# A change to a kernel

A Trainium2 kernel in raw Bass. Each change is traced through the code before it is run; then its result is given, and at the end why.

## The inputs

From the reference program:

~~~python
D_MODEL = 1024
BATCH = 1
SEQ = 256
DEPTH = 2
GRID_W = 64
CTX_LEN = 256
N_MIXERS = 4
Q_BLOCK = 128
ROPE_BASE = 10000.0
EPS = 1e-6
NEG_INF = -1e30
GQA_HEADS = 16
GQA_KV_HEADS = 4
GQA_HEAD_DIM = 64
MLA_HEADS = 16
MLA_NOPE_DIM = 64
MLA_ROPE_DIM = 32
MLA_V_DIM = 64
MLA_Q_LORA = 384
MLA_KV_LORA = 256
DIFF_HEADS = 8
DIFF_HEAD_DIM = 64
NA_HEADS = 16
NA_HEAD_DIM = 64
NA_ROWS = 8
NA_COLS = 16
NA_QROWS = Q_BLOCK // GRID_W
FFN_DIM = 2816
N_EVEN = (DEPTH + 1) // 2
N_ODD = DEPTH // 2
MIX_WIDTH = 1024
A_GROUPS = 4
A_GROUP_DIM = 128
A_WIDTH = A_GROUPS * A_GROUP_DIM
CHUNK = 128
SGU_LN_EPS = 1e-5
B_HEADS = 8
B_HEAD_DIM = 64
B_WIDTH = B_HEADS * B_HEAD_DIM
DECAY_LORA = 64
ICLR_LORA = 64
GATE_LORA = 128
B_IN = 3 * B_WIDTH + DECAY_LORA + ICLR_LORA + GATE_LORA
RWKV_GN_EPS = 64e-5
IN0 = 2 * A_WIDTH + B_IN
C_HEADS = 8
C_KV_HEADS = 2
C_GROUP = C_HEADS // C_KV_HEADS
C_HEAD_DIM = 64
C_WIDTH = C_HEADS * C_HEAD_DIM
KV_WIDTH = C_KV_HEADS * C_HEAD_DIM
N_BRANCH = 3
def setup_inputs(seed=0):
    out = dict(first_inputs(seed))
    for name, value in second_inputs(seed + 1).items():
        if name != "x":
            out[name + "_2"] = value
    return out
def setup_inputs(seed=0):
    import zlib
    import numpy as np
    out = dict(_drawn_inputs(seed))
    spreads = {}
    factors = {'norm1_g': 5.851,
     'gqa_q_norm_g': 8.0,
     'gqa_k_norm_g': 8.0,
     'mla_q_norm_g': 8.0,
     'mla_kv_norm_g': 8.0,
     'rwkv_w2_2': 4.327,
     'nsa_cmp_pos_k_2': 19.951,
     'moe_router_b_2': 3.997,
     'sgu_ln_b_2': 7.167,
     'rwkv_gn_b_2': 2.767}
    for name, (base, spread) in spreads.items():
        noise = np.random.default_rng([zlib.crc32(name.encode()), seed]).standard_normal(out[name].shape)
        drawn = base * np.exp(spread * noise) if base else spread * noise
        out[name] = jnp.asarray(drawn.astype(out[name].dtype))
    for name, factor in factors.items():
        out[name] = (out[name] * factor).astype(out[name].dtype)
    return out
~~~

## The kernel

This version passes the check below. Parts that the changes do not touch are left out, as marked.

~~~python
import math
from contextlib import ExitStack
import numpy as np
import concourse.bass as bass
from concourse import mybir
F32 = mybir.dt.float32
F32R = mybir.dt.float32r
ALU = mybir.AluOpType
ACT = mybir.ActivationFunctionType
AX = mybir.AxisListType.X
SQRT = "sqrt_and_others"
SLOT = 2048
# ... lines 13 to 27 left out
    def did(self, name, *events):
        self.n[name] = self.n.get(name, 0) + 1
        for ev in events:
            assert ev not in self.events, ev
            self.events[ev] = (name, self.n[name])
        return self.sem(name), 1
# ... lines 34 to 39 left out
    def at(self, *ev):
        if self.known is None:
            return None, 1
        return self.known[ev]
    def last(self, name):
        return name, self.n[name]
class Lane:
    def __init__(self, e, S):
        self.e, self.S, self.past = e, S, {}
    def wait_ge(self, name, v):
        if name is not None and self.past.get(name, 0) < v:
            self.e.wait_ge(self.S.sem(name), v)
            self.past[name] = v
# ... lines 53 to 60 left out
    def act(self, out, in_, func, **kw):
        return self.e.activation(out, in_, func, **kw)
    def stt(self, out, in0, s, in1, op0, op1):
        return self.e.scalar_tensor_tensor(out=out, in0=in0, scalar=s, in1=in1, op0=op0, op1=op1)
    def tt(self, out, in0, in1, op):
        return self.e.tensor_tensor(out, in0, in1, op)
    def ts(self, out, in0, s1, s2, op0, op1=None):
        if op1 is None:
            return self.e.tensor_scalar(out, in0, s1, None, op0)
        return self.e.tensor_scalar(out, in0, s1, s2, op0, op1)
    def cp(self, out, in_):
        return self.e.tensor_copy(out, in_)
    def recip(self, out, in_):
        return self.e.reciprocal(out, in_)
    def rmax(self, out, in_, negate=None):
        return self.e.tensor_reduce(out, in_, AX, ALU.max, negate=negate)
    def rsum(self, out, in_):
        return self.e.tensor_reduce(out, in_, AX, ALU.add)
    def memset(self, out, v):
        return self.e.memset(out, v)
    def scan(self, out, d0, d1):
        return self.e.tensor_tensor_scan(out, d0, d1, 0.0, ALU.mult, ALU.add)
# ... lines 83 to 88 left out
        self.chunk, self.unit, self.at, self.cn, self.ends = chunk, unit, at, cn, False
# ... lines 90 to 140 left out
        c, at, _, fill = self.units[u]
# ... lines 142 to 184 left out
    for half in range(2):
# ... lines 186 to 196 left out
        half = rot // 2
# ... lines 198 to 267 left out
        layer, m, half = JOBS[n][s // 2]
# ... lines 269 to 286 left out
    def ffn_up(names, idx, tiles, after=None):
# ... lines 288 to 323 left out
    for half in range(2):
# ... lines 325 to 340 left out
    for half in range(2):
# ... lines 342 to 419 left out
def col3(ap, n):
    return ap.rearrange("p (a o) -> p a o", o=1).broadcast_to([ap.shape[0], ap.shape[1], n])
# ... lines 422 to 438 left out
def program(nc, ctx, known):
    S = Signals(nc, ctx, known)
    did, at, landed, last = S.did, S.at, S.landed, S.last
# ... lines 442 to 458 left out
    R1, R2 = home("R1", 12288), home("R2", 12288)
# ... lines 460 to 462 left out
    SC, SCP, SM = sb("SC", 16), sb("SCP", 272)[:, :].rearrange("p (k n) -> p k n", n=34), sb("SM", 320)
# ... lines 464 to 497 left out
    ROOT, RT = SM[:, 32:40], SM[:, 40:48]
# ... lines 499 to 521 left out
    def bank(*label):
        return ps[known["bank", label] if known else 0]
# ... lines 524 to 574 left out
        both = N == 512
# ... lines 576 to 597 left out
        before = [i for i in range(k) if square_slot(n, i) == square_slot(n, k)]
# ... lines 599 to 602 left out
    def squares_pool(g, c):
# ... lines 604 to 606 left out
        for k in range(1, n["added"]):
# ... lines 608 to 610 left out
            g.tt(total, total, square_of(n, k), ALU.add).then_inc(*did("added", ("sa", c, k)))
# ... lines 612 to 615 left out
    def raw_high_act(a, c, k):
# ... lines 617 to 619 left out
        a.act(RAW[c][0][:, k, :], n["src"](k), ACT.Identity, scale=n["gain"](k, 0)).then_inc(*did("raw_hi", ("rh", c, k)))
# ... lines 621 to 642 left out
    def roots_dve(v, c):
        v.wait_ge(*at("rs", c))
        v.cp(RSB, bank("rs", c)[:, 0:256]).then_inc(*did("roots", ("rsb", c)))
# ... lines 646 to 667 left out
    def first_sums_dve(v):
        for q in range(1, 4):
            for i in (q - 1, q) if q == 1 else (q,):
                v.wait_ge(*at("sq4", i))
            v.tt(R1[:, 0:1024], R1[:, 0:1024], R1[:, 1024 * q:1024 * q + 1024], ALU.add).then_inc(*did("added_dve"))
            v.wait_ge(*last("added_dve"))
        v.tt(R1[:, 0:512], R1[:, 0:512], R1[:, 512:1024], ALU.add).then_inc(*did("added_dve", ("sq8",)))
# ... lines 675 to 700 left out
    def scale_dve(v, c, k, s):
# ... lines 702 to 705 left out
        if n["shift"] and not by_dve(c, k):
            v.tt(d, n["src"](k)[:, o:o + w], bank("rs", c)[:, o:o + w], ALU.mult).then_inc(*did("normed"))
            v.wait_ge(*last("normed"))
            v.ts(d, d, n["gain"](k, s), n["shift"](k, s), ALU.mult, ALU.add).then_inc(*did("normed", ("nx", c, k, s)))
# ... lines 710 to 712 left out
    def low_dve(v, c, k, s):
# ... lines 714 to 717 left out
        if n["shift"]:
            t = v.stt(HLO[:, k, z], n["dst"](k)[:, o:o + w], n["shift"](k, s), HHI[:, k, z], ALU.add, ALU.subtract)
# ... lines 720 to 795 left out
    def gains_dve(v):
# ... lines 797 to 800 left out
        v.ts(GF[:, 1:16:2], g, 1.0 / 1024, None, ALU.mult).then_inc(*did("start"))
# ... lines 802 to 878 left out
    def ada_out_dve(v, layer, m):
# ... lines 880 to 884 left out
        v.tt(o, bank("ada", layer, m)[:, 0:16].rearrange("p (j s) -> p j s", s=2), bias, ALU.add).then_inc(
            *did("mod", ("mod0", layer, m)))
        if m in (1, 4):
# ... lines 888 to 891 left out
            v.stt(go, o, 1.0, gb, ALU.add, ALU.mult).then_inc(*did("mod", ("mod", layer, m)))
# ... lines 893 to 921 left out
    def ada_job_dve(v, n):
# ... lines 923 to 925 left out
        for i, (layer, m, half) in enumerate(JOBS[n]):
            o = MOD[:, layer, 16 * m + 8 * half:16 * m + 8 * half + 8].rearrange("p (j s) -> p j s", s=2)
            adab = vcols["ada_b", (layer,)] + 8 * m + 4 * half
            t = v.tt(o, rows[:, :, 2 * i:2 * i + 2], col3(VEC[:, adab:adab + 4], 2), ALU.add)
        t.then_inc(*did("mod", ("mod0", n // 6, n % 6)))
        last_mod = ("mod0", n // 6, n % 6)
        for layer, m, half in JOBS[n]:
            if m in (1, 4):
# ... lines 934 to 937 left out
                v.stt(go, o, 1.0, col3(VEC[:, gb:gb + 4], 2), ALU.add, ALU.mult).then_inc(*did("mod", ("gains", layer, m, half)))
# ... lines 939 to 941 left out
    def ada_step_dve(v, j):
# ... lines 943 to 949 left out
        for kk in range(2):
# ... lines 951 to 956 left out
            for half in range(2):
# ... lines 958 to 962 left out
                if k == 0:
                    t = v.ts(a, w[:, sl], c, None, ALU.mult)
                else:
                    name_, value = last("ada_acc")
                    v.wait_ge(name_, value - 1)
                    t = v.stt(a, w[:, sl], c, a, ALU.mult, ALU.add)
# ... lines 969 to 976 left out
        for half in range(2):
# ... lines 978 to 986 left out
    def residual_dve(v, key, j, t0, N, gates, needs=()):
# ... lines 988 to 991 left out
        if gates is None:
            v.tt(x[:, j, t0:t0 + N], b[:, 0:N], x[:, j, t0:t0 + N], ALU.add).then_inc(*did("x", ("x", key, j)))
            return
        cols = gates(j)
        for i, (o, n, g) in enumerate(cols):
            t = v.stt(x[:, j, o:o + n], b[:, o - t0:o - t0 + n], g, x[:, j, o:o + n], ALU.mult, ALU.add)
# ... lines 998 to 1001 left out
    def out_pe(pe, key, st, N, X, needs, c, before=None, step=None):
# ... lines 1003 to 1032 left out
    def out_act(a, st, c, nxt, after=None):
# ... lines 1034 to 1047 left out
    class Ffn:
# ... lines 1049 to 1058 left out
        def up_act(self, a, j, half):
# ... lines 1060 to 1064 left out
            a.act(self.u(j, half), bank("up", self.key, j, half)[:, 0:self.N], ACT.Identity,
                  scale=V("ffn_conv_w", (self.layer, 1), c), bias=V("ffn_conv_b", (self.layer,), c)).then_inc(
                *did("conv_mid", ("mid", self.key, j, half)))
        def up_dve(self, v, j, half):
# ... lines 1069 to 1073 left out
            v.stt(u3[:, :, 1:256], p3[:, :, 0:255], V("ffn_conv_w", (self.layer, 0), c), u3[:, :, 1:256],
                  ALU.mult, ALU.add).then_inc(*did("conv_taps"))
            v.wait_ge(*last("conv_taps"))
            v.stt(u3[:, :, 0:255], p3[:, :, 1:256], V("ffn_conv_w", (self.layer, 2), c), u3[:, :, 0:255],
                  ALU.mult, ALU.add).then_inc(*did("conv_taps", ("tap", self.key, j, half)))
# ... lines 1079 to 1149 left out
        for half in range(2):
# ... lines 1151 to 1166 left out
        for half in range(2):
# ... lines 1168 to 1212 left out
    mx = SM[:, 0:32].rearrange("p (a n) -> p a n", n=8)
    class Attention:
        def __init__(self, key, heads, nk, items, q_ap, k_ap, v_ap, scale, PB, PT, out, parts, ready, values, own=None):
            self.key, self.nk, self.q, self.k, self.v = key, nk, q_ap, k_ap, v_ap
            self.scale, self.PB, self.PT, self.out, self.parts = scale, PB, PT, out, parts
# ... lines 1218 to 1220 left out
        def scores_pe(self, pe, i):
            pr, q0, nq, nk = self.items[i]
            bs = [take(pe, ("S", self.key, i, z), ("exp", self.key, i, z)) for z in range(2)]
# ... lines 1224 to 1230 left out
        def max_dve(self, v, i):
# ... lines 1232 to 1234 left out
            if i >= 2:
                v.wait_ge(*at("exp", self.key, i - 2, 1))
            for z in range(2):
                v.rmax(m[:, nq * z:nq * z + nq], rows3(bank("S", self.key, i, z)[:, :], 128 * nk), negate=True).then_inc(
                    *did("softmax"))
            v.wait_ge(*last("softmax"))
# ... lines 1241 to 1243 left out
            else:
                t = v.ts(m, m, self.scale, None, ALU.mult)
            t.then_inc(*did("softmax", ("max", self.key, i)))
# ... lines 1247 to 1249 left out
        def exp_act(self, a, i):
            pr, q0, nq, nk = self.items[i]
            m, sm = mx[:, i % 2, :], mx[:, 2 + i % 2, :]
# ... lines 1253 to 1255 left out
            for z in range(2):
                for q in range(nq):
                    c = nq * z + q
                    scale = self.own(q0 + q, slice(2 * pr + z, 2 * pr + z + 1)) if self.own else self.scale
                    t = a.act(self.p(i, z, q), bank("S", self.key, i, z)[:, 128 * nk * q:128 * nk * q + 128 * nk], ACT.Exp,
                              scale=scale, bias=m[:, c:c + 1], accum_out=sm[:, c:c + 1])
                t.then_inc(*did("exp", ("exp", self.key, i, z)))
        def normalise_dve(self, v, i):
            pr, q0, nq, nk = self.items[i]
            sm = mx[:, 2 + i % 2, :]
            v.wait_ge(*at("exp", self.key, i, 1))
            v.recip(sm[:, 4:4 + 2 * nq], sm[:, 0:2 * nq]).then_inc(*did("softmax"))
            v.wait_ge(*last("softmax"))
            for z in range(2):
                for q in range(nq):
                    t = v.ts(self.p(i, z, q), self.p(i, z, q), sm[:, 4 + nq * z + q:5 + nq * z + q], None, ALU.mult)
            t.then_inc(*did("softmax", ("weights", self.key, i)))
# ... lines 1273 to 1282 left out
        def copy(self, e, i, z):
# ... lines 1284 to 1287 left out
            t = e.act(d, s, ACT.Copy) if z else e.cp(d, s)
# ... lines 1289 to 1327 left out
    GK = SM[:, 48:64].rearrange("p (i n) -> p i n", n=4)
# ... lines 1329 to 1360 left out
        after = [[(gqa_sum_pe, 8), (gqa_sum_pe, 9), (gqa_sum_pe, 0), (gqa_sum_pe, 1), (gqa_rope_pe, 0), (gqa_rope_pe, 1)],
                 [(gqa_spread_pe, 8), (gqa_spread_pe, 9), (gqa_sum_pe, 2), (gqa_rope_pe, 2)],
                 [(gqa_rope_pe, 8), (gqa_rope_pe, 9), (gqa_sum_pe, 3), (gqa_rope_pe, 3)],
                 [(gqa_sum_pe, 4), (gqa_rope_pe, 4)], [(ada_turn_pe, 2), (gqa_sum_pe, 5), (gqa_rope_pe, 5)],
                 [(gqa_sum_pe, 6), (gqa_rope_pe, 6)]]
# ... lines 1366 to 1390 left out
    def gqa_act(a):
        def out(m):
# ... lines 1393 to 1395 left out
            a.act(g_dst(m), bank("gq", m)[:, :], ACT.Identity, scale=V("gqa_q_norm_g" if m < 8 else "gqa_k_norm_g", (0,))).then_inc(
# ... lines 1397 to 1425 left out
    def gqa_rope_dve(v, m):
# ... lines 1427 to 1432 left out
        v.tt(d, d, t, ALU.add).then_inc(*did("qk", ("gfin", m)))
    def gqa_dve(v):
# ... lines 1435 to 1454 left out
        for t4 in range(4):
            v.wait_ge(*at("gv", t4))
            v.cp(gVT[:, t4, :], bank("gv", t4)[:, 0:256]).then_inc(*did("v_copy", ("gvt", t4)))
            if t4 == 0:
# ... lines 1459 to 1462 left out
                v.ts(RQ, RQ, 0.125, None, ALU.mult).then_inc(*did("qk", ("rq",)))
# ... lines 1464 to 1537 left out
    def mla_rope_dve(v, j):
# ... lines 1539 to 1544 left out
        v.tt(d, d, t, ALU.add).then_inc(*did("qk", ("mrope", j)))
# ... lines 1546 to 1574 left out
        for half in range(2):
# ... lines 1576 to 1624 left out
        for half in range(2):
            hi_units(a, st.ahead[26 + half])
    def mla_dve(v):
# ... lines 1628 to 1630 left out
        for m in range(3):
            v.wait_ge(*at("mq_in", m))
            v.cp(mCQ[:, m, :], bank("mq_in", m)[:, 0:256]).then_inc(*did("latent", ("mcq", m)))
        for m in range(2):
            lo_units(v, st.ahead[4 + m])
            v.wait_ge(*at("mk_in", m))
            v.cp(mCK[:, m, :], bank("mk_in", m)[:, :]).then_inc(*did("latent", ("mck", m)))
        recip_dve(v, 3)
        v.wait_ge(*at("mk_in", 2))
        v.cp(mKR[0:32, :], bank("mk_in", 2)[96:128, :]).then_inc(*did("latent", ("mck", 2)))
# ... lines 1641 to 1663 left out
        for pr in range(8):
            lo_units(v, st.ahead[18 + pr])
            for hd in (2 * pr, 2 * pr + 1):
                t = v.cp(mK[64:96, hd, :], mKR[0:32, :])
        t.then_inc(*did("latent", ("mkrope",)))
        v.wait_ge(*at("mqr", 3))
        for half in range(2):
            lo_units(v, st.ahead[26 + half])
            for t4 in range(4):
                v.wait_ge(*at("mv_up", half, t4))
                v.cp(mVT[:, t4, 512 * half:512 * half + 512], bank("mv", half, t4)[:, :]).then_inc(
# ... lines 1675 to 1690 left out
    SNM, SRS, OMK, KRT = SM[:, 64:72], SM[:, 72:80], SM[:, 264:268], SM[:, 268:284]
    EC = SM[:, 112:116]
    MID = SM[:, 96:104].rearrange("p (f c) -> p f c", c=2)
    NMID = SM[:, 104:112].rearrange("p (f c) -> p f c", c=2)
    CE = -math.exp(-0.5)
# ... lines 1696 to 1812 left out
    def rwkv_in_act(a):
        def gate():
# ... lines 1815 to 1827 left out
            a.act(SRS, SRS, ACT.Sqrt, scale=1.0 / 128, bias=V("#1e-5", None)).then_inc(*did("root", ("sroot",)))
# ... lines 1829 to 1852 left out
        def keys():
# ... lines 1854 to 1858 left out
            for f in range(4):
                t = a.act(KH[:, f, :], AA[:, f, :], ACT.Identity, scale=V("rwkv_k_a_2", (0,), f), bias=OMK[:, f:f + 1])
# ... lines 1861 to 1863 left out
        def exponents():
            a.wait_ge(*at("ec0"))
            a.act(EC, EC, ACT.Exp, scale=CE).then_inc(*did("decay", ("ec",)))
            for f in range(4):
# ... lines 1868 to 1872 left out
                for c in range(2):
                    sl = slice(128 * c, 128 * c + 128)
                    a.act(EXS[f % 2][0][:, sl], LL[:, f, c, 0:128], ACT.Exp, scale=CE, bias=NMID[:, f, c:c + 1])
                    a.act(EXS[f % 2][1][:, sl], LL[:, f, c, 1:129], ACT.Exp, scale=CE, bias=NMID[:, f, c:c + 1])
                    t = a.act(EXS[f % 2][2][:, sl], LL[:, f, c, 1:129], ACT.Exp, scale=-CE, bias=MID[:, f, c:c + 1])
# ... lines 1878 to 1887 left out
    def rwkv_in_dve(v):
        v.ts(OMK, VEC[:, vcols["rwkv_k_a_2", (0,)]:vcols["rwkv_k_a_2", (0,)] + 4], -1.0, 1.0, ALU.mult, ALU.add).then_inc(
            *did("kk", ("omk",)))
        def gate():
            for c in range(2):
# ... lines 1893 to 1896 left out
                v.ts(m, m, -1.0 / 128, None, ALU.mult).then_inc(*did("centre", ("smean", c)))
# ... lines 1898 to 1902 left out
            for c in range(2):
                for g in range(4):
                    i = 4 * c + g
                    t = v.ts(sVN[c][:, g, :], sVN[c][:, g, :], SNM[:, i:i + 1], SRS[:, i:i + 1], ALU.add, ALU.mult)
# ... lines 1907 to 1914 left out
            v.tt(sTB, rows3(bank("stb")[:, :], 128), sBS, ALU.add).then_inc(*did("gate", ("stb",)))
            yield
            v.wait_ge(*at("stb"))
            for g in range(4):
                v.wait_ge(*at("sg", g))
                sc = SQ[:, g % 2, 0:256]
                v.stt(rows3(sc, 128), rows3(bank("sg", g)[:, 0:256], 128), V("sgu_ln_g_2", (0,), g), row3(sTB[:, g, :], 2),
                      ALU.mult, ALU.add).then_inc(*did("gate", ("sgb", g)))
# ... lines 1923 to 1925 left out
        def group(n, m):
# ... lines 1927 to 1929 left out
            v.stt(PBm[:, m, :], dif[n % 2], V("rwkv_mu_2", (0,), m), raw_t[n % 2][:, 1:257], ALU.mult, ALU.add).then_inc(
                *did("mixed", ("pm", m)))
        def low_rank():
# ... lines 1933 to 1941 left out
            for f in range(4):
                yield
                v.wait_ge(*at("g2", f))
                v.cp(G[:, f, :], bank("g2", f)[:, 0:256]).then_inc(*did("gate", ("low", "g2", f)))
        def keys():
            for f in range(4):
                v.wait_ge(*at("pm", 4 + f))
                v.ts(KK[:, f, :], KP(f), V("rwkv_k_k_2", (0,), f), None, ALU.mult).then_inc(*did("kk", ("kk", f)))
# ... lines 1950 to 1953 left out
            v.ts(KRT, KRT, 1e-12, None, ALU.max).then_inc(*did("kk"))
# ... lines 1955 to 1963 left out
        def exponents():
            v.wait_ge(*last("scan"))
            v.ts(MID, LL[:, :, :, 64], CE, None, ALU.mult)
            v.ts(NMID, LL[:, :, :, 64], -CE, None, ALU.mult).then_inc(*did("decay_mid", ("mid",)))
            v.tt(EC, LL[:, :, 0, 128], LL[:, :, 0, 64], ALU.subtract).then_inc(*did("decay_mid"))
            v.wait_ge(*last("decay_mid"))
            v.tt(EC, EC, LL[:, :, 1, 64], ALU.add).then_inc(*did("decay_mid", ("ec0",)))
# ... lines 1971 to 2110 left out
    def solve_act(a):
# ... lines 2112 to 2119 left out
        for c in range(2):
# ... lines 2121 to 2140 left out
            for g in range(2):
                a.wait_ge(*at("lz", c, 6, g))
                a.act(MZF[0:64, 4 * g:4 * g + 4, 64:128], rows3(bank("lz", c, 6, g)[0:64, 0:256], 64), ACT.Copy, scale=-1.0).then_inc(
# ... lines 2144 to 2154 left out
            a.act(NU, bank("nu", c)[:, :], ACT.Copy, scale=-1.0).then_inc(*did("rhs", ("nu", c)))
    def solve_dve(v):
# ... lines 2157 to 2186 left out
        for c in range(2):
# ... lines 2188 to 2210 left out
            v.cp(Y[:, :, lo_of(c):lo_of(c) + 128], rows3(bank("y", c)[:, :], 128)).then_inc(*did("grams", ("y", c)))
            if c == 0:
# ... lines 2213 to 2217 left out
                for hd in range(8):
                    f, o = hd // 2, 64 * (hd % 2)
                    t = v.ts(M0[o:o + 64, hd, :], b[o:o + 64, 64 * f:64 * f + 64], EC[o:o + 64, f:f + 1], None, ALU.mult)
# ... lines 2221 to 2241 left out
    OS = SM[:, 284:300].rearrange("p (c n) -> p c n", c=2)
# ... lines 2243 to 2250 left out
    def centre_dve(v, c):
        y = Y[:, :, of_chunk(c)]
        v.wait_ge(*at("om", c))
        v.stt(y, rows3(bank("om", c)[:, :], 128), -1.0 / 64, y, ALU.mult, ALU.add).then_inc(*did("outs", ("oc", c)))
# ... lines 2255 to 2283 left out
    def gate_out_dve(v, c):
        v.wait_ge(*at("on", c))
        for f in range(4):
            y = Y[:, f, of_chunk(c)]
            t = v.stt(y, y, V("rwkv_gn_b_2", (0,), f), BO[:, f, of_chunk(c)], ALU.add, ALU.add)
# ... lines 2289 to 2426 left out
    KS, KW = rows3(R1[:, 2048:2560], 256), rows3(R1[:, 2560:3072], 256)
    KC, VC, KST, KWT = (R1[:, 3072 + 256 * i:3328 + 256 * i] for i in range(4))
# ... lines 2429 to 2434 left out
    KCM, VCM = R1[:, 10896:10926], R1[:, 10928:11056]
    TP = [R1[:, 11056 + 256 * i:11312 + 256 * i] for i in range(2)]
    HP, SEL = R1[:, 11568:12080].rearrange("p (i n) -> p i n", i=2), CR[:, 1088:1120]
    GL = SM[:, 120:168]
    GV = GL.rearrange("p (q n) -> p q n", q=2)
    nperm, ncos, nsin = CR[:, 0:128], CR[:, 128:384], CR[:, 384:640]
    FEAT = [KC, VC, KST, KWT] + [QN[:, j, :] for j in range(4)]
    ROT = [(2, KST, KST), (3, KWT, KWT)] + [(4 + j, QN[:, j, :], QR[:, j, :]) for j in range(4)]
# ... lines 2443 to 2490 left out
    def compress_out_pe(pe):
        pe.wait_ge(*at("hc"))
        for i in range(2):
            b = take(pe, ("z2", i), ("cm", i))
            for g in range(2 if i else 1):
                for m in range(2):
# ... lines 2497 to 2502 left out
                    end = m == 1 and g == i
                    ev = (closes(p) if g == i else ()) + ((("z2", i),) if end else ())
                    if ev:
                        t.then_inc(*did("group", *ev))
    def conv_pe(pe):
        for j in range(4):
            if j == 3:
                nsa_scores_pe(pe, 0)
            for q in range(3):
                project_group(pe, L["conv"], 3 * j + q, ("cv", j, q), ("cvc", j, q), 256, hx(256, 256), normed(9))
                g = 3 * j + q
                if g < 6:
                    nsa_rot_pe(pe, g)
                if g < 4:
                    compress_pe(pe, g // 2, g % 2)
                if g == 4:
                    compress_turn_pe(pe)
                if g == 5:
                    compress_out_pe(pe)
                if g == 9:
                    nsa_scores_pe(pe, 1)
    def nsa_in_act(a):
        st = L["o_in"]
        for i in range(8):
            if i:
                hi_units(a, st.ahead[i])
            if i < 4:
                continue
            a.wait_ge(*at("np", i))
            a.act(FEAT[i], bank("np", i)[:, 0:256], ACT.Copy).then_inc(*did("features", ("feat", i)))
        hi_units(a, st.ahead[8])
        a.wait_ge(*at("d_cr", "nsa"))
        a.act(IDR, ident, ACT.Copy).then_inc(*did("masks"))
        a.act(MASKS[:, 0:128], CR[:, 640:768], ACT.Copy).then_inc(*did("masks"))
        a.act(MASKS[:, 128:256], CR[:, 640:768], ACT.Copy).then_inc(*did("masks"))
        a.act(MASKS[:, 256:286], CR[:, 1024:1054], ACT.Copy).then_inc(*did("masks"))
        a.act(MASKS[:, 288:544], CR[:, 768:1024], ACT.Copy).then_inc(*did("masks"))
        a.act(MASKS[:, 544:800], CR[:, 768:1024], ACT.Copy).then_inc(*did("masks", ("masks",)))
        for c in range(2):
            a.wait_ge(*at("nt", c))
            a.act(VST[:, :, c, :], bank("nt", c)[:, 0:256].rearrange("p (i n) -> p i n", i=2), ACT.Copy).then_inc(
                *did("features"))
            a.act(GL[:, 24 * c:24 * c + 24], bank("nt", c)[:, 256:280], ACT.Sigmoid).then_inc(*did("features", ("tok_n", c)))
    def compress_act(a, i):
        a.wait_ge(*at("z1", i))
        a.act(HP[:, i, :], bank("z1", i)[:, 0:256], ACT.Copy).then_inc(*did("gelu", ("hp", i)))
    def compress_gelu_act(a):
        a.wait_ge(*at("zt"))
        a.act(HC, bank("zt")[:, 0:128].rearrange("p (i m n) -> p i m n", i=2, m=2), ACT.Gelu_apprx_tanh).then_inc(
            *did("gelu", ("hc",)))
    def conv_act(a):
        for j in range(4):
            for q in range(3):
                hi_units(a, L["conv"].ahead[3 * j + q])
                a.wait_ge(*at("cv", j, q))
                a.act(PARTS3[q][:, j, :], bank("cv", j, q)[:, 0:256], ACT.Copy).then_inc(*did("features", ("cvc", j, q)))
                if (j, q) in ((0, 1), (1, 0)):
                    compress_act(a, j)
                if (j, q) == (1, 1):
                    compress_gelu_act(a)
                if (j, q) == (3, 0):
                    nsa_exp_act(a, 0)
            a.wait_ge(*at("cvout", j))
            a.act(HHI[:, 4 + j, 0:256], h[:, 4 + j, 0:256], ACT.Copy).then_inc(*did("h_hi", ("oh", 4 + j)))
    def nsa_in_dve(v):
        st = L["o_in"]
        for i in range(4):
            late_dve(v, 9, i, FEAT[i], ("np", i))
        for i in range(4, 8):
            lo_units(v, st.ahead[i])
        lo_units(v, st.ahead[8])
        compress_dve(v)
    def nsa_rot_dve(v, i):
        f, src, dst = ROT[i]
        v.wait_ge(*at("nrot", i))
        v.tt(TP[i % 2], bank("nr", i)[:, 0:256], nsin, ALU.mult).then_inc(*did("qk", ("nsin", i)))
        v.tt(dst, src, ncos, ALU.mult).then_inc(*did("qk"))
        v.wait_ge(*last("qk"))
        v.tt(dst, dst, TP[i % 2], ALU.add).then_inc(*did("qk", ("nrope", i)))
    def nsa_keys_dve(v):
# ... lines 2583 to 2590 stand in the diff
            v.memset(ZP[i][:, :, 30:32], 0.0)
        for i, src in enumerate((KC, VC)):
            v.wait_ge(*at("late", 9, i))
            for g in range(2):
                v.cp(Z2[i][0:64, g, :], src[64 * g:64 * g + 64, :])
                t = v.cp(Z2[i][64:128, g, 0:255], src[64 * g:64 * g + 64, 1:256])
            t.then_inc(*did("windows"))
            v.wait_ge(*last("windows"))
            pos = vcols[("nsa_cmp_pos_k_2", "nsa_cmp_pos_v_2")[i], (0,)]
            for g in range(2):
                for j in range(0, 16, 8):
                    z = Z2[i][:, g, :].rearrange("p (n j t) -> p j n t", j=8, t=2)[:, :, j // 8:j // 8 + 15, 0]
                    t = v.tt(ZP[i][:, j:j + 8, 15 * g:15 * g + 15], z, col3(VEC[:, pos + j:pos + j + 8], 15), ALU.add)
# ... lines 2604 to 2610 stand in the diff
        v.memset(ZC[:, :, 0:2], 0.0).then_inc(*did("short_conv"))
        for j in range(4):
            if j == 2:
                compress_out_dve(v)
            for q in range(3):
                lo_units(v, L["conv"].ahead[3 * j + q])
                if j < 2:
                    nsa_rot_dve(v, 3 * j + q)
            if j == 1:
                nsa_keys_dve(v)
            if j == 3:
                nsa_max_dve(v, 0)
                nsa_normalise_dve(v, 0)
            o = h[:, 4 + j, 0:256]
            v.wait_ge(*at("cvc", j, 2))
            v.tt(ZC[:, j, 2:258], CG[:, j, :], HD[:, j, :], ALU.mult).then_inc(*did("short_conv"))
            v.wait_ge(*last("short_conv"))
            v.ts(o, ZC[:, j, 2:258], V("conv_w_2", (0, 2), j), None, ALU.mult).then_inc(*did("short_conv"))
            v.wait_ge(*last("short_conv"))
            v.stt(o, ZC[:, j, 1:257], V("conv_w_2", (0, 1), j), o, ALU.mult, ALU.add).then_inc(*did("short_conv"))
            v.wait_ge(*last("short_conv"))
            v.stt(o, ZC[:, j, 0:256], V("conv_w_2", (0, 0), j), o, ALU.mult, ALU.add).then_inc(*did("short_conv"))
            v.wait_ge(*last("short_conv"))
            v.tt(o, o, BG[:, j, :], ALU.mult).then_inc(*did("short_conv", ("cvout", j)))
    def conv_pool(g):
        for j in range(4):
            g.wait_ge(*at("oh", 4 + j))
            g.tt(HLO[:, 4 + j, 0:256], h[:, 4 + j, 0:256], HHI[:, 4 + j, 0:256], ALU.subtract).then_inc(
# ... lines 2639 to 2647 stand in the diff
        pr, tile = i // 2, i % 2
        n = 128 + 128 * tile
        if i == 0:
            for ev in (("nkd",), ("tok_n", 1), ("cm", 0), ("cm", 1), ("masks",)):
                pe.wait_ge(*at(*ev))
        pe.wait_ge(*at("nrope", 2 + pr))
        bs = [take(pe, ("nS", i, z), ("nexpz", i, z)) for z in range(2)]
        for z in range(2):
            pe.mm(bs[z][:, 0:512] if tile else bs[z][:, 0:286], IDR, MASKS[:, 288:800] if tile else MASKS[:, 0:286],
                  True, False)
        for br in range(2):
            for z in range(2):
                o = 64 * z
                t = pe.mm(bs[z][:, n * br:n * br + n], QR[o:o + 64, pr, 128 * tile:128 * tile + 128],
                          NK[br][o:o + 64, pr // 2, 0:n], False, tile == 1 and br == 1)
        if tile == 0:
            for q in range(2):
                for z in range(2):
                    o, g = 64 * z, pr // 2
                    t = pe.mm(bs[z][:, 256 + 15 * q:271 + 15 * q], QN[o:o + 64, pr, 128 * q:128 * q + 128],
                              KCM[o:o + 64, 15 * g:15 * g + 15], False, q == 1)
# ... lines 2669 to 2708 stand in the diff
            v.tt(zb3(cm, 30), zb3(cm, 30), row3(CR[:, 1056:1086], 2), ALU.mult).then_inc(*did("softmax"))
            v.wait_ge(*last("softmax"))
            v.rsum(sm[:, 4:8], zb3(cm, 15)).then_inc(*did("softmax"))
            v.wait_ge(*last("softmax"))
            v.ts(sm[:, 4:8], sm[:, 4:8], 1e-30, None, ALU.max).then_inc(*did("softmax"))
            v.wait_ge(*last("softmax"))
        w = 4 if tile else 8
        v.recip(sm[:, 8:8 + w], sm[:, 0:w]).then_inc(*did("softmax"))
        v.wait_ge(*last("softmax"))
        gates = GV[:, tile, 6 * pr:6 * pr + 6].rearrange("p (z c) -> p z c", c=3)[:, :, 1:3]
        t = v.tt(zb3(sm[:, 8:12], 2), zb3(sm[:, 8:12], 2), gates, ALU.mult)
        if tile == 0:
            gates = GV[:, :, 6 * pr:6 * pr + 6].rearrange("p q (z c) -> p z q c", c=3)[:, :, :, 0]
            t = v.tt(zb3(sm[:, 12:16], 2), zb3(sm[:, 12:16], 2), gates, ALU.mult)
        t.then_inc(*did("softmax"))
        v.wait_ge(*last("softmax"))
        if tile == 0:
            v.tt(zb3(cm, 15), zb3(cm, 15), col3(sm[:, 12:16], 15), ALU.mult)
# ... lines 2727 to 2733 stand in the diff
            for c in range(4):
                if tile == 0 and half:
                    t = pe.transpose(b[0:15, 128 * c:128 * c + 128], pb[:, 512 + 15 * c:527 + 15 * c], ident)
                else:
                    o = 512 * half + 128 * c
                    t = pe.transpose(b[:, 128 * c:128 * c + 128], pb[:, o:o + 128], ident)
            t.then_inc(*did("turned", ("nturned", i, half)))
    def nsa_copy(e, i, half):
        rows = slice(0, 15) if half and i % 2 == 0 else slice(0, 128)
        e.wait_ge(*at("nturned", i, half))
        if i >= 2:
            e.wait_ge(*at("npv", i - 2))
        d, s = nPT[i % 2][rows, 512 * half:512 * half + 512], bank("nT", i, half)[rows, :]
        t = e.act(d, s, ACT.Copy) if half else e.cp(d, s)
        t.then_inc(*did("turned_act" if half else "turned_dve", ("npt", i, half)))
    nO = [None]
    def nsa_values_pe(pe, i):
        pr, tile = i // 2, i % 2
        g, pt = pr // 2, nPT[tile]
        if tile == 0:
            nO[0] = take(pe, ("nO", pr), ("nout", pr))
            keep(bank_of["nO", pr])
        for half in range(2):
            pe.wait_ge(*at("npt", i, half))
        if tile == 0:
            for z in range(2):
                pe.mm(nO[0][64 * z:64 * z + 64, 0:256], VCM[0:15, 64 * g:64 * g + 64], pt[0:15, 512 + 256 * z:768 + 256 * z],
                      True, False)
        for br in range(2):
            for kt in range(1 + tile):
                for z in range(2):
                    o = 512 * z + 256 * br + 128 * kt if tile else 256 * z + 128 * br
                    t = pe.mm(nO[0][64 * z:64 * z + 64, 128 * tile:128 * tile + 128], VS[br][:, kt, 64 * g:64 * g + 64],
                              pt[:, o:o + 128], False, (tile, br, kt) == (1, 1, 1))
        t.then_inc(*did("values", ("npv", i)))
        if tile:
            give(bank_of["nO", pr])
    def nsa_out_act(a, pr):
        a.wait_ge(*at("npv", 2 * pr + 1))
        a.act(h[:, pr, 0:256], bank("nO", pr)[:, 0:256], ACT.Copy).then_inc(*did("att_out", ("nout", pr)))
        a.wait_ge(*at("nout", pr))
        a.act(HHI[:, pr, 0:256], h[:, pr, 0:256], ACT.Copy).then_inc(*did("h_hi", ("oh", pr)))
    def nsa_pe(pe):
        for i in range(1, 10):
            if i < 7:
                nsa_scores_pe(pe, i + 1)
            if 1 <= i <= 8:
                nsa_turn_pe(pe, i - 1)
            if i >= 2:
                nsa_values_pe(pe, i - 2)
    def nsa_act(a):
        for i in range(11):
            if 1 <= i < 8:
                nsa_exp_act(a, i)
            if 2 <= i < 6:
                hi_units(a, L["o_out"].first[i - 2:i - 1])
            if 2 <= i < 10:
                nsa_copy(a, i - 2, 1)
            if i >= 4 and i % 2 == 0:
                nsa_out_act(a, i // 2 - 2)
    def nsa_dve(v):
        for i in range(1, 10):
            if i < 8:
                nsa_max_dve(v, i)
            if 2 <= i <= 8:
                nsa_normalise_dve(v, i - 1)
            if i >= 2:
                nsa_copy(v, i - 2, 0)
    def nsa_pool(g):
        lo_units_pool(g, L["o_out"].first)
        for f in range(4):
            g.wait_ge(*at("oh", f))
            g.tt(HLO[:, f, 0:256], h[:, f, 0:256], HHI[:, f, 0:256], ALU.subtract).then_inc(
                *did("h_lo_pool", ("ol", f)))
    def o_done(k):
        return [("ol", k)]
    W4 = R2[:, 9216:9600]
    lg, gg, mk, pos = (rows3(W4[:, 16 * i:16 * i + 16], 8) for i in range(4))
    oh1, oh2, tmp = (rows3(W4[:, 64 + 16 * i:80 + 16 * i], 8) for i in range(3))
    rm, RB = W4[:, 112:124], W4[:, 128:136]
    order8 = row3(CR[:, 384:392], 2)
    before, SEL8 = CR[:, 256:384], CR[:, 392:400]
# ... lines 2816 to 2847 left out
    def router_act(a):
# ... lines 2849 to 2856 left out
        a.act(rm[:, 2:4], rm[:, 2:4], ACT.Exp).then_inc(*did("exp", ("gap_exp",)))
    def router_dve(v):
# ... lines 2859 to 2861 left out
        def top(src, oh, mcol):
            step(v.rmax, mcol, src)
            step(v.tt, oh, src, col3(mcol, 8), ALU.is_equal)
            step(v.tt, oh, oh, order8, ALU.mult)
            step(v.rmax, rm[:, 6:8], oh)
            step(v.tt, oh, oh, col3(rm[:, 6:8], 8), ALU.is_equal)
# ... lines 2868 to 2870 left out
        v.tt(lg, rows3(bank("router")[:, 0:16], 8), row3(RB, 2), ALU.add).then_inc(*did("route", ("logits",)))
        v.wait_ge(*last("route"))
        top(lg, oh1, rm[:, 0:2])
        step(v.stt, tmp, oh1, -1e30, lg, ALU.mult, ALU.add)
        top(tmp, oh2, rm[:, 2:4])
        v.tt(mk, oh1, oh2, ALU.add).then_inc(*did("route", ("two",)))
# ... lines 2877 to 2879 left out
        step(v.cp, pos, rows3(bank("place")[:, 0:16], 8))
# ... lines 2881 to 2883 left out
        step(v.rmax, rm[:, 8:9], bank("place")[:, 16:24])
        v.cp(FLAG[:, :], rm[:, 8:9]).then_inc(*did("flag", ("flag",), ("flag0",)))
    def tokens_low(v, c):
        for half in range(2):
# ... lines 2888 to 2891 left out
    def gates_dve(v):
# ... lines 2893 to 2896 left out
        step(v.ts, rm[:, 4:6], rm[:, 2:4], 1.0, None, ALU.add)
        step(v.recip, rm[:, 4:6], rm[:, 4:6])
        step(v.tt, rm[:, 2:4], rm[:, 2:4], rm[:, 4:6], ALU.mult)
        step(v.tt, oh1, oh1, col3(rm[:, 4:6], 8), ALU.mult)
        step(v.tt, oh2, oh2, col3(rm[:, 2:4], 8), ALU.mult)
        v.tt(gg, oh1, oh2, ALU.add).then_inc(*did("route", ("gates",)))
        v.wait_ge(*at("gates_hi"))
        v.tt(GGP[1], gg, GGP[0], ALU.subtract).then_inc(*did("route", ("weights",)))
    GP = R2[:, 7680:7688]
    def of_pair(e):
        return slice(128 * (e % 2), 128 * (e % 2) + 128)
    def places_dve(v, r, e):
        if e >= 2:
            v.wait_ge(*at("placed", r, e // 2 - 1))
        for c in range(2):
            t = v.ts(PPR[:, c, of_pair(e)], CR[:, CAP * r:CAP * r + 128], pos[:, c, e:e + 1], mk[:, c, e:e + 1],
# ... lines 2913 to 3019 left out
    def experts_act(a, r):
# ... lines 3021 to 3060 left out
        def down(e):
            if e == 7:
                turn(7, 2)
            for half in range(2):
# ... lines 3065 to 3069 left out
                a.act(YSP[0][:, e % 2, 512 * half:512 * half + 512], bank("mdown", r, e, half)[:, :], ACT.Copy,
                      scale=GP[:, e:e + 1]).then_inc(*did("y_out", ("yhi", r, e, half)))
        experts(up, nothing, gather, down)
    def experts_dve(v, r):
# ... lines 3074 to 3076 left out
        def gather(p):
# ... lines 3078 to 3082 left out
            for kk in range(4):
                v.wait_ge(*at("gxlo", r, p, kk))
                v.cp(XSP[1][:, 2 * kk:2 * kk + 2, :], rows3(bank("gxlo", r, p, kk)[:, :], 256)).then_inc(
# ... lines 3086 to 3116 left out
        def scatter(n):
            for q in range(4):
# ... lines 3119 to 3122 left out
                v.tt(xx, rows3(bank("sc", r, n, q)[:, :], 256), xx, ALU.add).then_inc(*did("x", ("sx", r, n, q)))
# ... lines 3124 to 3297 left out
    def vector(v):
# ... lines 3299 to 3301 left out
        v.cp(SCP[:, :, 2:4], rows3(SC, 2)).then_inc(*did("start", ("scp",)))
# ... lines 3303 to 3426 left out
    for n, at, fills in F.pieces:
# ... lines 3428 to 3460 left out
~~~

## The check

Each version is built for the chip and then run in the instruction-level simulator with its race detector on. The run must end, and the outputs must be finite and agree with the reference within bounds. A version can fail by a data race, a semaphore race, a deadlock, NaN or inf, wrong values, a read of memory that it has not written, or a refusal by the build. The simulator fills memory that was never written with NaN and refuses most reads of bytes that still belong to an earlier tile.

## Change 1, to the kernel above

~~~diff
--- before.py
+++ after.py
@@ -2583,8 +2583,8 @@
         v.wait_ge(*at("nrope", 1))
         for g in range(2):
             for half in range(2):
-                v.cp(KS[64 * half:64 * half + 64, g, :], KST[64 * g:64 * g + 64, :])
-                t = v.cp(KW[64 * half:64 * half + 64, g, :], KWT[64 * g:64 * g + 64, :])
+                v.ts(KS[64 * half:64 * half + 64, g, :], KST[64 * g:64 * g + 64, :], 0.125, None, ALU.mult)
+                t = v.ts(KW[64 * half:64 * half + 64, g, :], KWT[64 * g:64 * g + 64, :], 0.125, None, ALU.mult)
         t.then_inc(*did("qk", ("nkd",)))
     def compress_dve(v):
         for i in range(2):
@@ -2604,7 +2604,7 @@
             t.then_inc(*did("windows", ("zp", i)))
     def compress_out_dve(v):
         v.wait_ge(*at("z2", 0))
-        v.cp(KCM, bank("z2", 0)[:, 0:30]).then_inc(*did("windows", ("cm", 0)))
+        v.ts(KCM, bank("z2", 0)[:, 0:30], 0.125, None, ALU.mult).then_inc(*did("windows", ("cm", 0)))
         v.wait_ge(*at("z2", 1))
         v.cp(VCM[0:15, :], bank("z2", 1)[0:15, 0:128]).then_inc(*did("windows", ("cm", 1)))
     def conv_dve(v):
@@ -2639,9 +2639,9 @@
                 *did("h_lo_pool", ("ol", 4 + j)))
     IDR = over("IDR", "R2", 4096, 128, F32R)[:, :]
     MASKS = over("MASKS", "R2", 4224, 800, F32R)[:, :]
-    nPB = [R2[:, 0:576], R2[:, 576:1600]]
+    nPB = [R2[:, 0:576], R2[:, 576:1600], R2[:, 5024:5600], R2[:, 5600:6624]]
     nPT = [R2[:, 1600:2624], R2[:, 2624:3648]]
-    NK, NST = (KS, KW), SM[:, 168:232].rearrange("p (a n) -> p a n", a=4)
+    NK, NST = (KS, KW), SM[:, 168:296].rearrange("p (a n) -> p a n", a=8)
     def zb3(ap, n):
         return ap.rearrange("p (z n) -> p z n", n=n)
     def nsa_scores_pe(pe, i):
@@ -2669,40 +2669,39 @@
         t.then_inc(*did("scores", ("nscores", i)))
     def nsa_max_dve(v, i):
         tile = i % 2
-        m, n = NST[:, tile, :], 128 + 128 * tile
+        m, pb, n = NST[:, i % 4, :], nPB[i % 4], 128 + 128 * tile
         v.wait_ge(*at("nscores", i))
-        if i >= 2:
-            v.wait_ge(*at("nexp", i - 2))
-            v.wait_ge(*at("nturned", i - 2, 1))
-        for z in range(2):
-            t = v.rmax(m[:, 2 * z:2 * z + 2], zb3(bank("nS", i, z)[:, 0:2 * n], n), negate=True)
-            if tile == 0:
-                t = v.rmax(m[:, 4 + 2 * z:6 + 2 * z], zb3(bank("nS", i, z)[:, 256:286], 15), negate=True)
-        t.then_inc(*did("softmax"))
-        v.wait_ge(*last("softmax"))
-        t = v.ts(m[:, 0:4], m[:, 0:4], 0.125, None, ALU.mult)
+        if i >= 4:
+            v.wait_ge(*at("nexp", i - 4))
+            v.wait_ge(*at("nturned", i - 4, 1))
         if tile == 0:
             for z in range(2):
-                t = v.tt(zb3(nPB[0][:, 512 + 30 * z:542 + 30 * z], 15), zb3(bank("nS", i, z)[:, 256:286], 15),
-                         col3(m[:, 4 + 2 * z:6 + 2 * z], 15), ALU.add)
-        t.then_inc(*did("softmax", ("nmax", i)))
+                t = v.rmax(m[:, 4 + 2 * z:6 + 2 * z], zb3(bank("nS", i, z)[:, 256:286], 15), negate=True)
+            t.then_inc(*did("softmax", ("nshort", i)))
+        v.rmax(m[:, 0:2], zb3(bank("nS", i, 0)[:, 0:2 * n], n), negate=True)
+        if tile == 0:
+            v.wait_ge(*at("nshort", i))
+            for z in range(2):
+                v.tt(zb3(pb[:, 512 + 30 * z:542 + 30 * z], 15), zb3(bank("nS", i, z)[:, 256:286], 15),
+                     col3(m[:, 4 + 2 * z:6 + 2 * z], 15), ALU.add)
+        v.rmax(m[:, 2:4], zb3(bank("nS", i, 1)[:, 0:2 * n], n), negate=True).then_inc(*did("softmax", ("nmax", i)))
     def nsa_exp_act(a, i):
         tile = i % 2
-        m, sm, n = NST[:, tile, :], NST[:, 2 + tile, :], 128 + 128 * tile
+        m, sm, pb, n = NST[:, i % 4, :], NST[:, 4 + i % 4, :], nPB[i % 4], 128 + 128 * tile
         a.wait_ge(*at("nmax", i))
         for z in range(2):
             for br in range(2):
                 c = 2 * z + br
-                t = a.act(nPB[tile][:, n * c:n * c + n], bank("nS", i, z)[:, n * br:n * br + n], ACT.Exp, scale=0.125,
+                t = a.act(pb[:, n * c:n * c + n], bank("nS", i, z)[:, n * br:n * br + n], ACT.Exp,
                           bias=m[:, c:c + 1], accum_out=sm[:, c:c + 1])
             t.then_inc(*did("exp", ("nexpz", i, z)))
         if tile == 0:
-            a.act(nPB[0][:, 512:572], nPB[0][:, 512:572], ACT.Exp, scale=0.125).then_inc(*did("exp", ("nexp", i)))
+            a.act(pb[:, 512:572], pb[:, 512:572], ACT.Exp).then_inc(*did("exp", ("nexp", i)))
         else:
             S.events["nexp", i] = S.events["nexpz", i, 1]
     def nsa_normalise_dve(v, i):
         pr, tile = i // 2, i % 2
-        sm, pb, n = NST[:, 2 + tile, :], nPB[tile], 128 + 128 * tile
+        sm, pb, n = NST[:, 4 + i % 4, :], nPB[i % 4], 128 + 128 * tile
         cm = pb[:, 512:572]
         v.wait_ge(*at("nexp", i))
         if tile == 0:
@@ -2727,7 +2726,7 @@
         z = zb3(pb[:, 0:4 * n], n)
         v.tt(z, z, col3(sm[:, 8:12], n), ALU.mult).then_inc(*did("softmax", ("nweights", i)))
     def nsa_turn_pe(pe, i):
-        tile, pb = i % 2, nPB[i % 2]
+        tile, pb = i % 2, nPB[i % 4]
         pe.wait_ge(*at("nweights", i))
         for half in range(2):
             b = take(pe, ("nT", i, half), ("npt", i, half))
~~~

### Trace

1. Hunks in order.
- H1 `nsa_keys_dve`: the copies into `KS`, `KW` become `v.ts(..., 0.125, mult)`; same views, same `("nkd",)`.
- H2 `compress_out_dve`: `KCM` is scaled by 0.125 out of bank `("z2", 0)`; same `("cm", 0)`.
- H3: `nPB` gains `R2[:, 5024:5600]` and `R2[:, 5600:6624]`; `NST` grows from `SM[:, 168:232]` (4 rows of 16) to `SM[:, 168:296]` (8 rows of 16).
- H4 `nsa_max_dve`: slots by `i % 4`, waits move to `i - 4`, the 0.125 multiply goes, new event `("nshort", i)`, instruction order changes.
- H5 `nsa_exp_act`: `m`, `sm`, `pb` by `i % 4`; both `scale=0.125` go.
- H6 `nsa_normalise_dve`: `sm` row `4 + i % 4`, `pb` by `i % 4`.
- H7 `nsa_turn_pe`: `pb = nPB[i % 4]`.

2. Scale (H1, H2, H5). Are all scores scaled exactly once? `nsa_scores_pe` uses `NK[br]` (`KS`, `KW`) and `KCM`, all three now times 0.125, a power of two and exact. Long branches: old exp(0.125·s − 0.125·max), new exp(s' − max') with s' = 0.125·s, equal. Short branch: old exp(0.125·(s − max)), new exp(s' − max'), equal. The mask from `IDR`×`MASKS` is no longer scaled, so it weighs 8 times more against the scores. In the long branches a masked entry was suppressed and remains so. In a fully masked short row the entries stay finite after the max is subtracted, and the multiply by `CR[:, 1056:1086]` with the `1e-30` floor follows. The mask constant is left out. `VCM` and `VS` are unscaled values. The operands are legal: one PSUM input and an SBUF output on VectorE, and single-input instructions for the keys.

3. New `nPB` bytes (H3). `R2` has 12288 columns. `IDR` takes 4096..4224 and `MASKS` 4224..5024, so slot 2 starts exactly at the end of `MASKS`. Slot 2 holds 576 columns, and tile 0 needs 4·128 + 60 = 572. Slot 3 holds 1024 = 4·256 for tile 1. Parity matches, since `i % 4` in {0, 2} is tile 0. `nPT` (1600..3648), `GP` (7680) and `W4` (9216) lie clear. Other users of `R2[:, 5024:6624]` in this phase would be in lines left out.

4. New `NST` bytes. 128 columns over `a=8` give n = 16, ending at 296 of 320. Rows 0..3 are 168..232, and rows 4..7 are 232..248, 248..264, 264..280, 280..296. Rows 6 and 7 alias `OMK` (264:268), `KRT` (268:284) and `OS` (284:300), which belong to the RWKV part. Can they be live? Row 6 is first written by the accumulator output of `nsa_exp_act(2)`. That follows `("nmax", 2)` and `("nscores", 2)`, from projections of a normed `x` (`normed(9)`, `late_dve(v, 9, ...)`). `OMK` is read by ScalarE in `rwkv_in_act` and written by VectorE. The RWKV outputs reach `x` through semaphore-signalled residuals before that norm. The accesses to `OS` are left out. `GL` ends at 168 and is untouched.

5. Writers before first reads. `m[:, 4:8]` is written by the short `rmax`, and `m[:, 0:2]`, `m[:, 2:4]` by the long ones. `sm[:, 0:4]` is written by `accum_out`, `sm[:, 4:8]` by `rsum`, and `sm[:, 8:8 + w]` by `recip`. `pb[:, 0:4n]` comes from the exps and `pb[:, 512:572]` from the two adds. On tile 0 the transposes read up to column 527 + 45 = 572. Each read has a writer under the same view for every slot.

6. Order inside `nsa_max_dve`, tile 0. The short maxima of banks z = 0, 1 run first, and the second carries `("nshort", i)`. The wait on it precedes the adds that read `m[:, 4:8]`, so the same-engine read-after-write has its semaphore. The `rmax` into `m[:, 0:2]` and the adds carry no increment. The last `rmax` carries `("nmax", i)`. The passing code has the same shape, with a loop whose last instruction alone signals. That alone proves nothing; the Trainium skill, "PSUM — Partial Sum Buffer", gives the VectorE queue as strict FIFO and says an increment attached to an engine instruction fires at its completion. No instruction between them reads another's output. ScalarE waits for `("nmax", i)` before touching either bank, so every VectorE read of `nS` precedes the exps, and no bank is shared between the engines.

7. Bank reuse. `take(pe, ("nS", i, z), ("nexpz", i, z))` frees a bank after ScalarE's exps of item i. Those follow `("nmax", i)`, which follows every VectorE read of both banks, the adds included. This covers the reorder.

8. Slot reuse on VectorE. The queue runs max0, norm0 (in `conv_dve`), then max1; max2, norm1, copy0; max3, norm2, copy1; up to max7, norm6, copy5; norm7, copy6; copy7. Trip i = 2 writes row 2 and slot 2 for the first time, with no wait needed. Trip i = 4 rewrites row 0 and slot 0 after `("nexp", 0)` and `("nturned", 0, 1)`, which cover the ScalarE reads of `m` and the PE reads of `pb`. Trip i = 7 waits on `("nexp", 3)` and `("nturned", 3, 1)`.

9. Slot reuse on ScalarE. exp4 overwrites `pb` slot 0 and `sm` row 4, last read by turn0 and norm0. The chain runs `("nweights", 0)` → turn0 → `("nturned", 0, 1)` → max4 → `("nmax", 4)` → exp4. Both halves of a turn are matmuls, which the Trainium skill, "TensorE: Matmul & The Clock Gate", says end in program order, so half 1's signal covers half 0. norm4 rewrites `sm[:, 4:16]` after `("nexp", 4)`, at the end of that same chain.

10. What did the dropped waits on `i - 2` also protect? They guarded `m`, `sm` and `pb`, now four deep. `nPT` keeps its own `("npv", i - 2)` wait in `nsa_copy`. The `nT` banks go through `take` with `("npt", i, half)`. The removed `v.wait_ge(*last("softmax"))` guarded the removed multiply and the adds, and the adds now have `("nshort", i)`.

11. Semaphore counts and deadlock. `softmax` is incremented by VectorE alone. Per item it was 2 increments in max; now it is 2 for tile 0 and 1 for tile 1, and `did`/`at` recount them. `("nshort", i)` is unique for i = 0, 2, 4, 6 and is waited on after its own issue. The cross-engine waits refer to older items than before, so no new cycle forms.

12. Weighing. The arithmetic is equivalent, every slot reuse has a semaphore chain, and no printed line shows a fault. The riskiest new access is exp4's write into `nPB[0]` and `NST` row 4, closed by `v.wait_ge(*at("nturned", i - 4, 1))` ahead of `("nmax", i)`. The residual risk lies in unprinted users of `R2[:, 5024:6624]` and `SM[:, 232:296]`. The version is expected to pass.

Verdict before the run: it passes the check (chance of passing: 77 in 100).

### Result

The version passed the check. It also gave the right result on a Trainium2 chip.

## Why change 1 passed

A near version failed with a data race:

~~~text
PsumBankConflict: PSUM bank conflict (core 0): Activation READ(ps4) and the earlier DVE READ(ps4) both use PSUM bank 4, partitions 0-31, and nothing orders them: the earlier instruction is DVE instruction #1530 and engine Activation is only synchronized with DVE instructions through #1529.
Prior Instruction I-23079 : DVE TensorTensor wait:S[s_softmax]>=201 out=[dt.float32@R2_set+512:[[12288, 128], [1, 30]]] in=[dt.float32@ps4_set+256:[[512, 128], [1, 30]], dt.float32@SM_set+172:[[320, 128], [1, 2], [0, 15]]] op=AluOpType.add 
[cut]
~~~

From that version to this one:

~~~diff
--- before.py
+++ after.py
@@ -2675,15 +2675,15 @@
             v.wait_ge(*at("nexp", i - 4))
             v.wait_ge(*at("nturned", i - 4, 1))
-        for z in range(2):
-            if tile == 0:
-                v.rmax(m[:, 4 + 2 * z:6 + 2 * z], zb3(bank("nS", i, z)[:, 256:286], 15), negate=True)
-            t = v.rmax(m[:, 2 * z:2 * z + 2], zb3(bank("nS", i, z)[:, 0:2 * n], n), negate=True)
-        t.then_inc(*did("softmax", ("nmax", i)))
         if tile == 0:
-            v.wait_ge(*at("nmax", i))
             for z in range(2):
-                t = v.tt(zb3(pb[:, 512 + 30 * z:542 + 30 * z], 15), zb3(bank("nS", i, z)[:, 256:286], 15),
-                         col3(m[:, 4 + 2 * z:6 + 2 * z], 15), ALU.add)
+                t = v.rmax(m[:, 4 + 2 * z:6 + 2 * z], zb3(bank("nS", i, z)[:, 256:286], 15), negate=True)
             t.then_inc(*did("softmax", ("nshort", i)))
+        v.rmax(m[:, 0:2], zb3(bank("nS", i, 0)[:, 0:2 * n], n), negate=True)
+        if tile == 0:
+            v.wait_ge(*at("nshort", i))
+            for z in range(2):
+                v.tt(zb3(pb[:, 512 + 30 * z:542 + 30 * z], 15), zb3(bank("nS", i, z)[:, 256:286], 15),
+                     col3(m[:, 4 + 2 * z:6 + 2 * z], 15), ALU.add)
+        v.rmax(m[:, 2:4], zb3(bank("nS", i, 1)[:, 0:2 * n], n), negate=True).then_inc(*did("softmax", ("nmax", i)))
     def nsa_exp_act(a, i):
         tile = i % 2
@@ -2693,6 +2693,4 @@
             for br in range(2):
                 c = 2 * z + br
-                if tile == 0 and br:
-                    a.wait_ge(*at("nshort", i))
                 t = a.act(pb[:, n * c:n * c + n], bank("nS", i, z)[:, n * br:n * br + n], ACT.Exp,
                           bias=m[:, c:c + 1], accum_out=sm[:, c:c + 1])
~~~

The most fragile place is the pair of `nS` banks on tile 0. VectorE reads them with `rmax` and with the adds into `pb[:, 512 + 30 * z:542 + 30 * z]`, and ScalarE reads them in `nsa_exp_act` after `a.wait_ge(*at("nmax", i))`. The Trainium skill, "PSUM — Partial Sum Buffer", says two engines on one bank and quadrant collide, reads against reads and disjoint columns included. The line that holds is the closing `v.rmax(m[:, 2:4], ...)`, which carries `("nmax", i)` and is issued after both adds.

In the near version `("nmax", i)` came before the adds, and `("nshort", i)` was awaited only `if tile == 0 and br`. The `z = 0`, `br = 0` exp could therefore read columns 0..128 of its bank while the add read 256..286; the exps after it were behind the wait. The message names that add: I-23079, a TensorTensor reading `ps4_set+256`, with second input `SM_set+172` (168 + 4, row 0 of `NST`) and output `R2_set+512` (slot 0). It is DVE #1530, and Activation was synchronized only through #1529. The Activation read is cut from the message; it is likely the `z = 0`, `br = 0` exp. Message and skill page agree. The kernel before the change was safe the same way: `("nmax", i)` sat on the last add. The near version on a chip: not run.

The trace in hindsight. Step 6 decided it: `("nmax", i)` rides on the last VectorE instruction of `nsa_max_dve`, after every VectorE read of both banks. Step 7 extends this to bank reuse. Steps 2, 3 and 4 rested on left-out lines: the mask constant, other users of `R2[:, 5024:6624]`, and the accesses to `OS`. Step 4's claim that RWKV results reach `x` before `normed(9)` was inferred, not traced. The pass with the race detector settles those aliases and the mask scale for these inputs. Step 12 named slot reuse as the riskiest access, while the near version shows the bank shared with ScalarE was the tighter spot.

To carry over. When the instructions of a VectorE stage that reads a PSUM bank before ScalarE reads the same bank and quadrant are reordered, check that an event ScalarE waits on, directly or through a chain of other engines' waits, before its first read of that bank sits on the last VectorE read of the bank, or on a later VectorE engine instruction or drain, counting reads of other columns.
